# A change to a kernel

A Trainium2 kernel in raw Bass. Each change is traced through the code before it is run; then its result is given, and at the end why.

## The inputs

From the reference program:

~~~python
D_MODEL = 1024
BATCH = 1
SEQ = 256
DEPTH = 2
N_DENSE = (DEPTH + 1) // 2
N_MOE = DEPTH // 2
MLA_HEADS = 8
MLA_NOPE = 64
MLA_ROPE = 32
MLA_QK = MLA_NOPE + MLA_ROPE
MLA_V = 64
MLA_Q_RANK = D_MODEL // 4
MLA_KV_RANK = D_MODEL // 4
ROPE_BASE = 10000.0
Q_BLOCK = 128
GLA_HEADS = 4
GLA_DK = 64
GLA_DV = 128
GLA_GATE_RANK = 16
GLA_TAU = 16.0
GLA_CHUNK = 16
POOL_WINDOWS = (2, 4, 8, 16)
POOL_GROUP = 128
POOL_WIDTH = 4 * POOL_GROUP
N_BRANCH = 3
BRANCH_WIDTH = 512
D_FF = 2816
N_EXPERTS = 8
TOP_K = 2
D_EXPERT = 1408
EPS = 1e-6
IN_SPLITS = (MLA_Q_RANK, MLA_KV_RANK, MLA_ROPE,
             GLA_HEADS * GLA_DK, GLA_HEADS * GLA_DK, GLA_HEADS * GLA_DV, GLA_GATE_RANK, GLA_HEADS * GLA_DV,
             POOL_WIDTH, N_BRANCH * D_MODEL)
D_IN = sum(IN_SPLITS)
kernel_name = 'hybrid_mla_gla_pool_gated_moe'
_drawn_inputs = setup_inputs
def setup_inputs(seed: int = 0) -> dict:
    key = jax.random.key(seed)
    ks = jax.random.split(key, 32)
    f32 = jnp.float32
    def w(k, shape, fan_in):
        return jax.random.normal(k, shape, f32) * fan_in ** -0.5
    def gain(k, shape):
        return 1.0 + 0.05 * jax.random.normal(k, shape, f32)
    x = jax.random.normal(ks[0], (BATCH, SEQ, D_MODEL), f32)
    offset = jax.random.randint(ks[1], (BATCH, 1), 0, 1024, dtype=jnp.int32)
    positions = jnp.arange(SEQ, dtype=jnp.int32)[None, :] + offset
    return {
        'x': x,
        'positions': positions,
        'g_mix': gain(ks[2], (DEPTH, D_MODEL)),
        'w_in': w(ks[3], (DEPTH, D_MODEL, D_IN), D_MODEL),
        'g_cq': gain(ks[4], (DEPTH, MLA_Q_RANK)),
        'w_uq': w(ks[5], (DEPTH, MLA_Q_RANK, MLA_HEADS * MLA_QK), MLA_Q_RANK),
        'g_ckv': gain(ks[6], (DEPTH, MLA_KV_RANK)),
        'w_ukv': w(ks[7], (DEPTH, MLA_KV_RANK, MLA_HEADS * (MLA_NOPE + MLA_V)), MLA_KV_RANK),
        'g_qk_q': gain(ks[8], (DEPTH, MLA_QK)),
        'g_qk_k': gain(ks[9], (DEPTH, MLA_QK)),
        'w_gla_gate_up': w(ks[10], (DEPTH, GLA_GATE_RANK, GLA_HEADS * GLA_DK), GLA_GATE_RANK),
        'b_gla_gate': 0.1 * jax.random.normal(ks[11], (DEPTH, GLA_HEADS * GLA_DK), f32),
        'g_gla_out': gain(ks[12], (DEPTH, GLA_DV)),
        'w_pool': w(ks[13], (DEPTH, len(POOL_WINDOWS), POOL_GROUP, POOL_GROUP), POOL_GROUP),
        'pool_scale': gain(ks[14], (DEPTH, POOL_WIDTH)),
        'w_branch': w(ks[15], (DEPTH, N_BRANCH, BRANCH_WIDTH, D_MODEL), BRANCH_WIDTH),
        'w_out': w(ks[16], (DEPTH, D_MODEL, D_MODEL), D_MODEL),
        'g_ffn': gain(ks[17], (DEPTH, D_MODEL)),
        'w_ffn_gate': w(ks[18], (N_DENSE, D_MODEL, D_FF), D_MODEL),
        'w_ffn_up': w(ks[19], (N_DENSE, D_MODEL, D_FF), D_MODEL),
        'w_ffn_down': w(ks[20], (N_DENSE, D_FF, D_MODEL), D_FF),
        'w_router': w(ks[21], (N_MOE, D_MODEL, N_EXPERTS), D_MODEL),
        'w_exp_gate': w(ks[22], (N_MOE, N_EXPERTS, D_MODEL, D_EXPERT), D_MODEL),
        'w_exp_up': w(ks[23], (N_MOE, N_EXPERTS, D_MODEL, D_EXPERT), D_MODEL),
        'w_exp_down': w(ks[24], (N_MOE, N_EXPERTS, D_EXPERT, D_MODEL), D_EXPERT),
    }
def setup_inputs(seed=0):
    import zlib
    import numpy as np
    out = dict(_drawn_inputs(seed))
    spreads = {}
    factors = {'g_cq': 3.548, 'g_ckv': 2.795, 'g_qk_q': 4.46, 'g_qk_k': 4.525}
    for name, (base, spread) in spreads.items():
        noise = np.random.default_rng([zlib.crc32(name.encode()), seed]).standard_normal(out[name].shape)
        drawn = base * np.exp(spread * noise) if base else spread * noise
        out[name] = __import__('jax').numpy.asarray(drawn.astype(out[name].dtype))
    for name, factor in factors.items():
        out[name] = (out[name] * factor).astype(out[name].dtype)
    return out
~~~

## The kernel

This version passes the check below. Parts that the changes do not touch are left out, as marked.

~~~python
import concourse.bass as bass
from concourse import mybir
from contextlib import ExitStack
import numpy as np
D, T, DEPTH, P = 1024, 256, 2, 128
KD = D // P
TT = T // P
H, NOPE, ROPE, DV = 8, 64, 32, 64
QK = NOPE + ROPE
HALF = ROPE // 2
RANK = D // 4
KR = RANK // P
# ... lines 13 to 16 left out
NG = len(WINDOWS)
# ... lines 18 to 41 left out
HALF_OF = {f"{c}{g}": 2 * UNIT_LOADS.index(f"{c}{g}") for c in "GUD" for g in range(len(GROUPS))}
# ... lines 43 to 46 left out
RW = 4
BATCHES = [(0, 2), (2, 3), (5, 3)]
BATCH_IN = {1: 1, 3: 2}
BATCH_AFTER = {j: k for k, j in enumerate((7, 8, 9, 10, 13, 14, 15, 16))}
# ... lines 51 to 57 stand in the diff
    what = list(EXPERT_AFTER.get(j, ()))
    if e == 0 and j == INFO_AFTER:
        what.append(("info", 0))
    if e in BATCH_IN and j in BATCH_AFTER:
# ... lines 62 to 90 left out
    bank, n = AUX[key]
# ... lines 92 to 95 left out
PIECES = 4
# ... lines 97 to 108 left out
W_IN = {"va": (C_GV, 256), "vb": (C_GV + 256, 272), "cq": (C_Q, 256), "ckv": (C_KV, 288), "gq": (C_GQ, 256), "gk": (C_GK, 256),
# ... lines 110 to 117 left out
HALF_K = {"oga": 0, "ogb": 1}
PIECE_WORDS = {x: KD // (2 if x in HALF_K else 1) // PIECES * W_IN[x][1] if x in W_IN else 512 for x in SPLIT}
OPEN = ["oga"] + [f"g{i}" for i in range(0, 12, 2)] + ["out0", "out1"]
USED = [PIECES if x in OPEN else PIECES - 1 for x in SPLIT]
# ... lines 122 to 126 left out
def half_place(j):
    i = j // 2
    half = 0 if UNIT_LOADS[i][0] == "D" else j % 2
    same = [x for x in range(i % NSLOT, len(UNIT_LOADS), NSLOT) if half == 0 or UNIT_LOADS[x][0] != "D"]
    return half, len(same), same.index(i)
NB = 6
QUADS = [f"{a}{hf}" for a in range(TT) for hf in range(2)]
MIX_USES = (["hm00", "hm01", "va", "hm10", "hm11", "vb0", "vb1", "cq", "ckv0", "ckv1", "gq", "lt0", "lt1", "lr", "gk"]
# ... lines 135 to 138 left out
            + [f"v{v}c{c}" for v in (0, 1) for c in range(2)] + ["o3"]
            + [f"v{v}c{c}" for v in range(2, LEVELS + 1) for c in range(2)] + ["go0", "go1"]
            + [f"b0{hf}{a}" for hf in range(2) for a in range(2)] + ["b200", "b201", "yt0", "yt1", "b210", "b211"]
            + ["b100", "b101", "b110", "b111", "mt00", "mt01", "w00", "w01", "mt10", "mt11", "w10", "w11",
               "hf00", "hf10", "hf01", "hf11"])
USES = [(L, u) for L in range(DEPTH) for u in MIX_USES]
USES[5:5] = [(-1, "par")]
def place_uses():
    where, count, ends, turn = {}, [0] * NB, [], 0
    for L, name in USES:
        b, turn = turn, (turn + 1) % NB
        where[(L, name)] = (b, count[b])
        count[b] += 1
# ... lines 152 to 154 left out
USE, MIX_END = place_uses()
def hybrid_trunk(nc, A, out):
# ... lines 157 to 159 left out
    ADD, SUB, MUL, MAX, MIN = ALU.add, ALU.subtract, ALU.mult, ALU.max, ALU.min
    ctx = ExitStack()
    with ctx:
# ... lines 163 to 168 left out
        def sem(name):
            if name not in sems:
                sems[name] = ctx.enter_context(nc.semaphore(name))
            return sems[name]
        ring = sb("ring", [P, NSLOT, SLOT])
        x_tok = sb("x_tok", [P, TT, D])
        hT, = over(("hT", [P, KD, T], F32))
# ... lines 176 to 213 left out
        _, yA_hi, yA_lo = over(("scr_low", [P, 2048], F32), ("yA_hi", [P, KB, T], F32R), ("yA_lo", [P, KB, T], F32R))
# ... lines 215 to 220 left out
        mg_hi, mg_lo = over(("mg_hi", [P, KD, T], F32R), ("mg_lo", [P, KD, T], F32R))
        _, yB_hi, yB_lo = over(("qk_low", [P, 2048], F32), ("yB_hi", [P, KB, T], F32R), ("yB_lo", [P, KB, T], F32R))
        y_parts = {0: (yA_hi, yA_lo), 2: (yB_hi, yB_lo), 1: (yA_hi, yA_lo)}
        psel, _, pall = over(("psel", [P, TT, NE, CAP], F32R), ("qk_mid", [P, 512], F32), ("pall", [P, TT, NE, CAP], F32R))
# ... lines 225 to 237 left out
        ident = sb("ident", [P, P])
# ... lines 239 to 282 left out
        _, rt8, rf8, msel, wt, pos = (us[:, P + i * TT * NE:P + (i + 1) * TT * NE].rearrange("p (a e) -> p a e", a=TT)
                                       for i in range(6))
# ... lines 285 to 300 left out
        PS = ctx.enter_context(nc.psum_tensor("PS", [P, 8, 512], F32))
# ... lines 302 to 305 left out
        def use(L, name):
            b, n = USE[(L, name)]
            return PS[:, b, :], sem(f"bank_full{b}"), sem(f"bank_free{b}"), n
# ... lines 309 to 354 left out
        def rest_lo(dve, u, j):
# ... lines 356 to 358 left out
            hi, lo = split_parts(u, j)
            dve.tensor_tensor(lo, ring[:, (j // 2) % NSLOT, w0:w0 + words], hi.bitcast(F32), SUB).then_inc(sem(f"lo_ready{b}"), 1)
        def rest_half(dve, u, j, part):
# ... lines 362 to 365 left out
            hi, lo = (x[:, part * n:(part + 1) * n] for x in split_parts(u, j))
# ... lines 367 to 377 left out
        def piece_done(eng, L, name, p):
# ... lines 379 to 383 left out
            if p < PIECES - 1 or last in OPEN:
                eng.wait_ge(sem("piece_used"), sum(USED) * before + sum(USED[:y]) + p + 1)
# ... lines 386 to 390 left out
        def piece_no(L, name, p):
            return PIECES * (len(SPLIT) * L + SPLIT_NO[name]) + p
        def piece_of(L, name, p):
            n = PIECE_WORDS[name]
            s, _ = slot_of(L, name)
            return ring[:, s, p * n:(p + 1) * n], m_hi[:, p, 0:n], m_lo[:, p, 0:n]
        block = ctx.enter_context(nc.Block())
        @block.sync
        def _(sp):
            x_rows = A["x"].rearrange("b (a p) d -> p (b a) d", p=P)
            sp.dma_start(x_tok[:, 0, :], x_rows[:, 0, :]).then_inc(sem("x_in0"), 16)
# ... lines 402 to 404 left out
            def mixer_read(L, name):
                if name in SPLIT:
                    sp.wait_ge(sem("m_lo_ready"), piece_no(L, name, PIECES - 1) + 1)
# ... lines 408 to 412 left out
            def mixer_load(L, name):
                s, _ = slot_of(L, name)
                i = LOADS.index(name)
                if i == NSLOT - 1 and L == 0:
                    sp.wait_ge(use(-1, "par")[1], 1)
# ... lines 418 to 421 left out
                def put(src, cols, first=0):
                    kk = src.shape[0] // P
                    dst = ring[:, s, first:first + kk * cols].rearrange("p (k c) -> p k c", k=kk)
                    sp.dma_start(dst, kp(src)).then_inc(sem(f"slot_full{s}"), 16)
                if name == "va" and L == 0:
                    c0, cn = W_IN[name]
# ... lines 428 to 431 left out
                elif name in HALF_K:
                    c0, cn = W_IN[name]
                    kh = HALF_K[name]
                    put(w_in[L, kh * 512:(kh + 1) * 512, c0:c0 + cn], cn)
                elif name in W_IN:
                    c0, cn = W_IN[name]
# ... lines 438 to 442 left out
                elif name == "pool":
                    dst = ring[:, s, 0:NG * P].rearrange("p (g c) -> p g c", g=NG)
                    sp.dma_start(dst, A["w_pool"][L].rearrange("g p c -> p g c")).then_inc(sem(f"slot_full{s}"), 16)
# ... lines 446 to 448 left out
                elif name in GATE_LOADS:
                    j, kh = divmod(int(name[1:]), 2)
                    put(w_in[L, kh * 512:(kh + 1) * 512, C_G + j * 512:C_G + (j + 1) * 512], 512)
                else:
                    kh, c = divmod(int(name[3]), 2)
                    put(A["w_out"][L, kh * 512:(kh + 1) * 512, c * 512:(c + 1) * 512], 512)
            def unit_loads(kind, wg, wu, wd, x, uo):
                wg, wu, wd = wg[x], wu[x], wd[x]
                for i, name in enumerate(UNIT_LOADS):
# ... lines 458 to 466 left out
                    for half in range(2):
                        dst = ring[:, s, half * words:(half + 1) * words]
                        if name[0] == "D":
                            if half:
                                src = wd[g0 * P:(g0 + gn) * P, :].rearrange("(k p) c -> p k c", p=P)
                                dst = ring[:, s, 0:gn * D].rearrange("p (k c) -> p k c", k=gn)
                                sp.dma_start(dst, src).then_inc(sem(f"half_full{s}0"), 16)
                        else:
# ... lines 475 to 477 left out
                            sp.dma_start(dst.rearrange("p (k c) -> p k c", k=KD // 2), src).then_inc(sem(f"half_full{s}{half}"), 16)
            for i, name in enumerate(LOADS):
                mixer_load(0, name)
                if i == 0:
                    sp.dma_start(x_tok[:, 1, :], x_rows[:, 1, :]).then_inc(sem("x_in1"), 16)
# ... lines 483 to 509 left out
        def _(pe):
            def begin(L, name):
                bank, full, free, n = use(L, name)
                if n >= 1:
                    pe.wait_ge(free, n)
                return bank, full
# ... lines 516 to 521 left out
            def evacuated(L, name):
                _, _, free, n = use(L, name)
                pe.wait_ge(free, n + 1)
            def turn_h(L, which, a, c):
                w = 2 * L + (which == "hf")
                bank, full = begin(L, f"{which}{a}{c}")
                if w == 2 * DEPTH - 1:
                    evacuated(L, f"w{c}{a}")
                    rows = x_tok
                else:
                    pe.wait_ge(sem("xn_ready"), norm_block(w, a, c) + 1)
                    rows = xn
                for i in range(4):
                    mm = pe.transpose(bank[:, i * P:(i + 1) * P], rows[:, a, (4 * c + i) * P:(4 * c + i + 1) * P], ident[:, :])
                mm.then_inc(full, 1)
# ... lines 537 to 541 left out
            def used_piece(mm, L, name, p, full=None):
                if p < PIECES - 1 or name in OPEN:
                    mm.then_inc(sem("piece_used"), 1)
                else:
                    mm.then_inc(full, 1)
            def by_pieces(L, name, groups, x_hi=h_hi, x_lo=h_lo, k0=0, total=KD, ahead={}, opening={}):
                cols = W_IN[name][1] if name in W_IN else 512
                per = PIECE_WORDS[name] // cols
                for p in range(PIECES):
                    if p in ahead:
                        ahead[p]()
                    pe.wait_ge(sem("m_lo_ready"), piece_no(L, name, p) + 1)
                    _, hi, lo = piece_of(L, name, p)
                    hi, lo = (x.rearrange("p (k c) -> p k c", c=cols) for x in (hi, lo))
                    for g, (full, dsts) in enumerate(groups):
                        if p == 0 and g in opening:
                            opening[g]()
                        for x, (dst, c0, m, a) in enumerate(dsts):
                            for k in range(per):
                                kt = k0 + p * per + k
                                w = slice(c0, c0 + m)
                                t = slice(0, T) if a is None else slice(a * P, (a + 1) * P)
                                whi, wlo, xhi, xlo = hi[:, k, w], lo[:, k, w], x_hi[:, kt, t], x_lo[:, kt, t]
                                for y, (ww, xx) in enumerate(((whi, xhi), (whi, xlo), (wlo, xhi))):
                                    l, r = (ww, xx) if a is None else (xx, ww)
                                    mm = pe.matmul(dst, l, r, start=(kt == 0 and x == 0 and y == 0),
                                                   stop=(kt == total - 1 and y == 2), skip_group_check=True)
                        if p == PIECES - 1 and name not in OPEN and g < len(groups) - 1:
                            mm.then_inc(full, 1)
                    used_piece(mm, L, name, p, full)
            def token_after_token(L, name, dsts, fulls, x_hi=h_hi, x_lo=h_lo, k0=0, total=KD, between={}, source=None):
                cols = W_IN[name][1] if name in W_IN else 512
                per = PIECE_WORDS[name] // cols
                for a in range(TT):
                    for p in range(PIECES):
                        for ahead in between.get((a, p), ()):
                            ahead()
                        if a == 0:
                            pe.wait_ge(sem("m_lo_ready"), piece_no(L, name, p) + 1)
                        _, hi, lo = piece_of(L, name, p)
                        hi, lo = (x.rearrange("p (k c) -> p k c", c=cols) for x in (hi, lo))
                        for k in range(per):
                            kt = k0 + p * per + k
                            if source and kt % 4 == 0:
                                evacuated(L, f"{source}{a}{kt // 4}")
                            t = slice(a * P, (a + 1) * P)
                            for y, (xx, ww) in enumerate(((x_hi, hi), (x_lo, hi), (x_hi, lo))):
                                mm = pe.matmul(dsts[a], xx[:, kt, t], ww[:, k, :],
                                               start=(kt == 0 and y == 0 and (a == 0 or fulls[0] is not None)),
                                               stop=(kt == total - 1 and y == 2), skip_group_check=True)
                        if a == TT - 1:
                            used_piece(mm, L, name, p, fulls[a])
                    if a == 0 and fulls[0] is not None:
                        mm.then_inc(fulls[0], 1)
# ... lines 596 to 601 left out
            def zeros(n, b):
                for _ in range(n):
                    pe.matmul(PS[:, b, :], zb[:, :], zb[:, :].unsqueeze(1).broadcast_to([P, 4, P]), start=True, stop=True,
                              skip_group_check=True)
# ... lines 606 to 609 left out
            def parameters():
                pe.wait_ge(sem("params_in"), 16 * len(PARAMS))
                bank, full = begin(-1, "par")
                pe.transpose(bank[:, 0:NPAR], ring[0:NPAR, NSLOT - 1, 0:P], ident[0:NPAR, 0:NPAR]).then_inc(full, 1)
            def mixer(L):
# ... lines 615 to 618 left out
                token_after_token(L, "va", [bank[:, a * 256:(a + 1) * 256] for a in range(TT)], [None, full],
                                  between={(0, 2 if L else 3): [lambda: turn_h(L, "hm", 1, 0)], (1, 0): [lambda: turn_h(L, "hm", 1, 1)]}, source="hm")
                if L == 0:
                    parameters()
                groups = []
# ... lines 624 to 629 left out
                groups = []
# ... lines 631 to 665 left out
                for kh in range(2):
                    by_pieces(L, f"og{'ab'[kh]}", [(full, [(bank, 0, 512, a)]) for a, (bank, full) in enumerate(out_gates)],
                              k0=kh * KD // 2)
# ... lines 669 to 687 left out
                def gate(i, ahead={}):
                    groups = []
                    if i == 0:
                        pe.wait_ge(sem("rnb_set"), 2 * L + 1)
                    for a in range(TT):
                        groups.append((sem(f"gate_full{a}"), [(PS[:, 6 + a, :], 0, 512, a)]))
# ... lines 694 to 803 left out
                def branch(n, hf, ahead={}):
                    groups = []
                    for a in range(TT):
                        bank, full = begin(L, f"b{n}{hf}{a}")
                        groups.append((full, [(bank, 0, 512, a)]))
                    pe.wait_ge(sem("y_lo_ready"), (NBR + 1) * L + {0: 1, 2: 2, 1: 4}[n])
                    by_pieces(L, f"br{n}{hf}", groups, *y_parts[n], total=KB, ahead=ahead)
                def turn_merged(hf, tokens=range(TT)):
                    for a in tokens:
                        bank, full = begin(L, f"mt{hf}{a}")
                        pe.wait_ge(sem("merged"), 4 * L + 2 * hf + a + 1)
                        for i in range(4):
# ... lines 816 to 828 stand in the diff
                def turn_first_half():
                    turn_h(L, "hf", 0, 0), turn_h(L, "hf", 1, 0)
                branch(0, 0), branch(0, 1)
                branch(2, 0)
                turn_y()
                branch(2, 1)
                branch(1, 0)
                branch(1, 1, {2: lambda: turn_merged(0)})
                w0 = [begin(L, f"w0{a}") for a in range(TT)]
                evacuated(L, "mt00"), evacuated(L, "mt01")
                out_part(0, w0, {2: lambda: turn_merged(1, [0]), 3: lambda: turn_merged(1, [1])})
                evacuated(L, "mt10"), evacuated(L, "mt11")
                out_part(2, w0)
                w1 = [begin(L, f"w1{a}") for a in range(TT)]
                out_part(1, w1, {PIECES - 1: turn_first_half})
                out_part(3, w1)
                if L < DEPTH - 1:
                    turn_h(L, "hf", 0, 1)
            def mixer_left(L, b):
                pe.wait_ge(sem(f"bank_free{b}"), MIX_END[L][b])
            def used(mm, u, j):
                mm.then_inc(sem(f"split_used{half_buffer(u, j)[0]}"), 1)
            def parts(u, j):
                wait_hi(pe, u, j)
                wait_lo(pe, u, j)
                hi, lo = split_parts(u, j)
                if UNIT_LOADS[j // 2][0] != "D":
                    hi, lo = (x.rearrange("p (k c) -> p k c", k=KD // 2) for x in (hi, lo))
                return hi, lo
            def dense(u, first=False):
                def three(dst, whi, wlo, xhi, xlo, start, stop):
                    pe.matmul(dst, whi, xhi, start=start, stop=False, skip_group_check=True)
                    pe.matmul(dst, whi, xlo, start=False, stop=False, skip_group_check=True)
                    return pe.matmul(dst, wlo, xhi, start=False, stop=stop, skip_group_check=True)
                def down(a, j, hi, lo):
                    g0, gn = GROUPS[int(UNIT_LOADS[j // 2][1])]
                    tok = slice(a * P, (a + 1) * P)
# ... lines 866 to 871 left out
                for j in range(HALVES):
# ... lines 873 to 878 left out
                    hi, lo = parts(dense_unit(u), j)
# ... lines 880 to 893 left out
                    else:
                        up = name[0] == "U"
                        for t in range(g0, g0 + gn):
# ... lines 897 to 901 left out
                            for k in range(KD // 2):
                                kt = (j % 2) * KD // 2 + k
                                if first and j < 2 and t == g0 and k == 0:
                                    evacuated(0, f"hf0{j}"), evacuated(0, f"hf1{j}")
                                c = slice((t - g0) * P, (t - g0 + 1) * P)
                                mm = three(PS[:, tile_bank(t), up * T:(up + 1) * T], hi[:, k, c], lo[:, k, c],
                                           h_hi[:, kt, :], h_lo[:, kt, :], kt == 0, kt == KD - 1)
                            if up and j % 2 == 1 and t < g0 + gn - 1:
                                mm.then_inc(sem("tile_full"), 1)
                            if first and j == 0 and t == g0:
                                turn_h(0, "hf", 1, 1)
# ... lines 913 to 915 left out
                if not first:
                    for a in range(TT):
                        for j in range(HALVES - NSPLIT, HALVES):
                            if a == 1 and j == HALVES - 1:
                                turn_h(1, "hm", 0, 0), turn_h(1, "hm", 0, 1)
                            mm = down(a, j, *parts(dense_unit(u), j))
                            if a == 1:
# ... lines 923 to 938 stand in the diff
                dense(i)
            mixer(1)
            rank_of = PS[:, LOGIT_BANKS[0], NE:2 * NE], PS[:, LOGIT_BANKS[0], 2 * NE:3 * NE]
            totals = PS[:, LOGIT_BANKS[1], NE:2 * NE]
            idle_bank = USE[(1, "w10")][0]
            LAST_BANK = LOGIT_BANKS[1]
            pe.wait_ge(sem("tri_ready"), 1)
# ... lines 946 to 955 stand in the diff
                e0, ne = BATCHES[0]
                n = ne * CAP
                for part, rows in enumerate((htok_hi, htok_lo)):
                    done = sem(("htok_hi_ready", "htok_lo_ready")[part])
                    for a in tokens:
                        pe.wait_ge(done, a + 1 if pair < KD // 4 else TT + a + 1)
                        for i in range(2):
                            t = 2 * pair + i
                            mm = pe.matmul(PS[:, 2 * pair + part, i * n:(i + 1) * n], rows[:, a, t * P:(t + 1) * P],
                                           psel[:, a, e0:e0 + ne, :], start=(a == 0 and i == 0), stop=(a == TT - 1),
                                           skip_group_check=True)
                    if a == TT - 1:
                        mm.then_inc(sem(("first_hi_full", "first_lo_full")[part]), 1)
            def first_gathered(r, pairs):
                pe.wait_ge(sem("first_hi_copied"), KD // 2 * r + pairs)
                pe.wait_ge(sem("first_lo_copied"), KD // 2 * r + pairs)
# ... lines 972 to 975 left out
            pe.matmul(rank_of[1], tri, msel[:, 1, :], start=False, stop=True, skip_group_check=True).then_inc(sem("rank_full"), 1)
            zeros(LEAD_ZEROS[2], LAST_BANK)
# ... lines 978 to 1017 left out
            def expert(r, e, n):
# ... lines 1019 to 1046 left out
                for j in range(HALVES):
# ... lines 1048 to 1050 left out
                    hi, lo = parts(expert_unit(n), j)
# ... lines 1052 to 1108 left out
        def _(pool):
# ... lines 1110 to 1142 left out
            for L in range(DEPTH):
# ... lines 1144 to 1168 left out
                for g, w in enumerate(WINDOWS):
# ... lines 1170 to 1173 left out
                _, f, _, n = use(L, "pt7")
# ... lines 1175 to 1178 left out
            _, f, _, n = use(DEPTH - 1, "pl1")
# ... lines 1180 to 1182 left out
                               channel_multiplier=-1).then_inc(sem("tri_ready"), 1)
            y = out.rearrange("b (a p) d -> p (b a) d", p=P)
            for a in range(TT):
                for c in range(2):
                    _, _, free, n = use(DEPTH - 1, f"w{c}{a}")
                    pool.wait_ge(free, n + 1)
                pool.dma_start(y[:, a, :], x_tok[:, a, :]).then_inc(sem("residual_out"), 16)
            pool.wait_ge(sem("residual_out"), 16 * TT)
            def rows_added(r):
                pool.wait_ge(sem("rows_known"), r + 1)
                for e in range(NE):
                    n = r * NE + e
                    pool.wait_ge(sem("first_ready"), n + 1)
# ... lines 1196 to 1217 left out
        def _(act):
            rows = ring[:, NSLOT - 1, 0:P]
            act.dma_start(gain, A["g_mix"][0:1, :].broadcast_to([P, D])).then_inc(sem("gain_in"), 16)
# ... lines 1221 to 1228 left out
            def full(L, name):
                bank, f, free, n = use(L, name)
                act.wait_ge(f, n + 1)
                return bank, free
            def freed(L, name):
                _, _, free, n = use(L, name)
                act.wait_ge(free, n + 1)
# ... lines 1236 to 1239 left out
            def split(L, name, pieces=range(PIECES)):
                s, r = slot_of(L, name)
                if (L, name) == (0, "va") and max(pieces) < PIECES // 2:
# ... lines 1243 to 1245 left out
                for p in pieces:
                    piece_done(act, L, name, p)
                    raw, hi, _ = piece_of(L, name, p)
                    act.activation(hi, raw, ACT.Copy).then_inc(sem("m_hi_ready"), 1)
            FIRST, LAST = range(PIECES - 1), [PIECES - 1]
            def load_gain(w):
                act.dma_start(gain, A[("g_mix", "g_ffn")[w % 2]][w // 2:w // 2 + 1, :].broadcast_to([P, D])).then_inc(sem("gain_in"), 16)
            def squared(w, a):
# ... lines 1254 to 1257 left out
                act.activation(squares, x_tok[:, a, :], ACT.Square, accum_out=ssn[:, a:a + 1]).then_inc(sem("squared"), 1)
            def roots(w):
                act.wait_ge(sem("squared"), 2 * w + 2)
                act.activation(inv_rms(w), ssn[:, :], ACT.Sqrt, bias=eps[:, 0:1], scale=1.0 / D).then_inc(sem("rn_ready"), 1)
            def high(w, a, c):
# ... lines 1263 to 1269 stand in the diff
            def token_high(a, c):
                d = slice(c * 512, (c + 1) * 512)
                act.wait_ge(sem("xn_ready"), norm_block(2 * DEPTH - 1, a, c) + 1)
                act.activation(htok_hi[:, a, d], xn[:, a, d], ACT.Copy).then_inc(sem("htok_hi_ready"), 1)
            def spread(w):
                act.wait_ge(sem("rnb_full"), w + 1)
                act.activation(rnb[:, :], PS[:, 6, 0:T], ACT.Copy).then_inc(sem("rnb_set"), 1)
            def mixer(L):
# ... lines 1278 to 1285 left out
                if L == 0:
                    bank, free = full(-1, "par")
                    act.activation(par[:, :], bank[:, 0:NPAR], ACT.Copy).then_inc(free, 1)
                    freed(-1, "par")
                    c = PCOL["g_qk_q"]
                    act.activation(par[NOPE:QK, c:c + 2 * DEPTH], ones[NOPE:QK, 0:2 * DEPTH], ACT.Copy).then_inc(sem("gains_ready"), 1)
# ... lines 1292 to 1309 left out
                for a in range(TT):
# ... lines 1311 to 1313 left out
                    act.activation(krt[:, 0, a, :], bank[:, RANK:RANK + ROPE], ACT.Copy, scale=inv_rms(w, a)).then_inc(sem("kr_in"), 1)
                act.wait_ge(sem("latent_inverse"), L + 1)
                for a in range(TT):
                    bank, free = full(L, f"ckv{a}")
                    act.activation(latn[:, a, RANK:2 * RANK], bank[:, 0:RANK], ACT.Copy, scale=rl[:, 2 + a:3 + a]).then_inc(free, 1)
# ... lines 1319 to 1363 left out
                for x in QUADS:
                    a, hf = int(x[0]), int(x[1])
                    bank, free = full(L, f"tq{x}")
                    act.activation(q[:, 4 * hf:4 * hf + 4, a * P:(a + 1) * P], bank[0:QK, :].rearrange("p (h t) -> p h t", h=4),
                                   ACT.Copy, scale=pcol("g_qk_q", L, QK)).then_inc(free, 1)
# ... lines 1369 to 1427 left out
                def turned(h):
# ... lines 1429 to 1432 left out
                    act.activation(PT[:, h % 2, :], bank[:, 0:3 * P], ACT.Copy).then_inc(free, 1)
                def values(i):
                    bank, free = full(L, f"o{i}")
                    act.activation(ys[:, i, :], bank[:, 0:T], ACT.Copy).then_inc(free, 1)
# ... lines 1437 to 1468 left out
                split(L, "out3", FIRST)
                high(w + 1, 0, 0), high(w + 1, 1, 0)
                split(L, "out3", LAST)
                if L == DEPTH - 1:
                    token_high(0, 0), token_high(1, 0)
                for j in range(2):
                    round_hi(act, (L, 0), j, L, 0)
# ... lines 1476 to 1481 stand in the diff
                round_hi(act, (L, 0), 2, L, 0)
                if L < DEPTH - 1:
                    load_gain(w + 2)
# ... lines 1485 to 1487 left out
            def dense(u, first=False):
                def gate_up(g):
# ... lines 1490 to 1494 left out
                    act.activation(hid_hi[:, g0:g0 + gn, :], hidf[:, 0:gn, :], ACT.Copy).then_inc(sem("hid_hi_ready"), 1)
                for j in range(HALVES):
                    for _, g in DENSE_AFTER.get(j - NSPLIT, ()):
# ... lines 1498 to 1515 left out
            def first_tokens(r, pair):
                e0, ne = BATCHES[0]
                act.wait_ge(sem("first_hi_full"), KD // 2 * r + pair + 1)
# ... lines 1519 to 1521 left out
            def rows_out(r, e, n):
# ... lines 1523 to 1532 left out
                act.activation(ye[0:CAP, e % 2, 0:512], PS[0:CAP, 6, :], ACT.Copy, scale=rw[0:CAP, e:e + 1]).then_inc(sem("first_ready"), 1)
            def expert(r, e, n):
                for j in range(HALVES + 1):
                    if j == ESPLIT - 1 and e > 0:
                        rows_out(r, e - 1, n - 1)
                    for what, g in high_after(e, j - ESPLIT):
# ... lines 1539 to 1548 left out
                        elif what == "tr":
# ... lines 1550 to 1552 left out
                            act.activation(hdT_hi[:, g0:g0 + gn, :], PS[:, 4 + b, 0:gn * CAP].rearrange("p (k c) -> p k c", k=gn),
                                           ACT.Copy).then_inc(sem("hdT_hi_ready"), 1)
# ... lines 1555 to 1558 left out
            def one_pass(r):
# ... lines 1560 to 1562 left out
                if isinstance(r, int):
# ... lines 1564 to 1567 left out
                    act.wait_ge(sem("rn_set"), 2 * DEPTH)
                    act.activation(rsp[:, :, 0], inv_rms(2 * DEPTH - 1), ACT.Copy).then_inc(sem("rsp_ready"), 1)
# ... lines 1570 to 1582 left out
        def _(dve):
            step = Chain(dve, sem("dve_step"))
            def full(L, name):
                bank, f, free, n = use(L, name)
                dve.wait_ge(f, n + 1)
                return bank, free
            def freed(L, name):
                _, _, free, n = use(L, name)
                dve.wait_ge(free, n + 1)
# ... lines 1592 to 1630 left out
            def rope_factors():
                dve.wait_ge(sem("rope_tables"), 1)
                dve.wait_ge(sem("grope_in"), 16 * 2 * DEPTH)
# ... lines 1634 to 1661 left out
            def gained(w, a, c):
# ... lines 1663 to 1666 left out
                dve.tensor_tensor(xn[:, a, d], x_tok[:, a, d], gain[:, d], MUL).then_inc(sem("xn_ready"), 1)
# ... lines 1668 to 1691 left out
            def split(L, name, pieces=range(PIECES)):
                for p in pieces:
                    dve.wait_ge(sem("m_hi_ready"), piece_no(L, name, p) + 1)
                    raw, hi, lo = piece_of(L, name, p)
                    dve.tensor_tensor(lo, raw, hi.bitcast(F32), SUB).then_inc(sem("m_lo_ready"), 1)
            FIRST, LAST = range(PIECES - 1), [PIECES - 1]
            def mixer(L):
# ... lines 1699 to 1881 left out
                def y_low(n):
                    i = (0, 2).index(n)
                    dve.wait_ge(sem("y_hi_ready"), 2 * L + i + 1)
                    hi, lo = y_parts[n]
# ... lines 1886 to 1930 left out
                def yt_low(a):
                    bank, free = full(L, f"yt{a}")
                    hi, lo = (y[:, :, a * P:(a + 1) * P] for y in y_parts[1])
                    dve.wait_ge(sem("yt_hi_ready"), 2 * L + a + 1)
                    dve.scalar_tensor_tensor(lo, bank.rearrange("p (h t) -> p h t", t=P), pcol("g_gla_out", L),
                                             hi.bitcast(F32), MUL, SUB).then_inc(free, 1)
                    freed(L, f"yt{a}")
                    dve.engine_nop().then_inc(sem("y_lo_ready"), 1)
                def gated(n, m):
# ... lines 1940 to 1942 left out
                    dst = merged[:, a, hf * 512:(hf + 1) * 512] if n == 0 else g
                    dve.scalar_tensor_tensor(dst, g, 1.0, bank, ADD, MUL).then_inc(free, 1)
                def merge(n, m):
                    hf, a = divmod(m, 2)
                    g = gates[:, 2 * n + hf, a, :]
                    dst = merged[:, a, hf * 512:(hf + 1) * 512]
                    freed(L, f"b{n}{hf}{a}")
                    ins = dve.tensor_tensor(dst, dst, g, ADD)
# ... lines 1951 to 1954 left out
                def merged_low(m):
                    hf, a = divmod(m, 2)
                    bank, free = full(L, f"mt{hf}{a}")
                    y = (slice(None), slice(4 * hf, 4 * hf + 4), slice(a * P, (a + 1) * P))
                    dve.wait_ge(sem("mg_hi_ready"), 4 * L + m + 1)
                    dve.tensor_tensor(mg_lo[y], bank.rearrange("p (k t) -> p k t", t=P), mg_hi[y].bitcast(F32), SUB).then_inc(free, 1)
# ... lines 1961 to 1967 left out
                yt_low(0), yt_low(1)
                split(L, "br10", [0]), merge(2, 0), split(L, "br10", [1]), merge(2, 1), split(L, "br10", [2, 3])
                gated(2, 2), split(L, "br11", [0]), gated(2, 3), split(L, "br11", [1]), merge(2, 2)
# ... lines 1971 to 1976 stand in the diff
                    dve.scalar_tensor_tensor(x, bank, 0.5, x, MUL, ADD).then_inc(free, 1)
                    freed(L, f"w{c}{a}")
                split(L, "out0", [0])
# ... lines 1980 to 1987 left out
                x_plus(0, 0)
                split(L, "out1", LAST)
                x_plus(0, 1)
                gained(w + 1, 0, 0), gained(w + 1, 1, 0)
                split(L, "out3", FIRST)
                if L < DEPTH - 1:
                    low(w + 1, 0, 0), low(w + 1, 1, 0)
                    split(L, "out3", LAST)
                else:
                    split(L, "out3", LAST)
                    token_low(0, 0), token_low(1, 0)
                if L < DEPTH - 1:
                    rest_lo(dve, (L, 0), 0)
                x_plus(1, 0), gained(w + 1, 0, 1)
                if L == DEPTH - 1:
# ... lines 2003 to 2010 stand in the diff
                    rest_half(dve, (L, 0), 1, 1)
                if L < DEPTH - 1:
                    low(w + 1, 0, 1)
# ... lines 2014 to 2080 left out
            def first_tokens(r, pair):
                e0, ne = BATCHES[0]
                dve.wait_ge(sem("first_lo_full"), KD // 2 * r + pair + 1)
# ... lines 2084 to 2142 left out
            def most_rows():
                step(dve.tensor_tensor(rsm[:, 0:2], rt8[:, :, 1], rt8[:, :, 0], SUB))
                inverse(2 * DEPTH - 1)
                dve.tensor_tensor(rsm[:, 0:2], rsm[:, 0:2], inv_rms(2 * DEPTH - 1), MUL).then_inc(sem("logit_gap"), 1)
                dve.wait_ge(sem("rsp_ready"), 1)
                dve.tensor_tensor(rsp[:, :, 1], inv_rms(2 * DEPTH - 1), rsp[:, :, 0].bitcast(F32), SUB).then_inc(sem("rsp_ready"), 1)
# ... lines 2149 to 2207 left out
        self.eng, self.sem, self.n = eng, sem, 0
# ... lines 2209 to 2232 left out
~~~

## The check

Each version is built for the chip and then run in the instruction-level simulator with its race detector on. The run must end, and the outputs must be finite and agree with the reference within bounds. A version can fail by a data race, a semaphore race, a deadlock, NaN or inf, wrong values, a read of memory that it has not written, or a refusal by the build. The simulator fills memory that was never written with NaN and refuses most reads of bytes that still belong to an earlier tile. The race detector takes semaphore waits and drains, with what follows from them, as order. Queue order serves between TensorE's matmuls and transposes, except in the row-tile case below; on another engine it does not order a compute instruction's write after an earlier compute instruction's read, whatever the distance. It also counts as data races, when nothing orders them, two engines on one PSUM bank and 32-partition quadrant, reads included; two matmuls from different row tiles of one tiling mode into one bank and quadrant; and two Pool instructions in which different Q7 cores both read or both write the same 16 partitions, the cores being counted from each operand's start partition. A wait on an engine's compute instruction covers its earlier compute instructions. Most reads of SBUF or PSUM bytes last written under another tensor's name are refused, padding included.

## Change 1, to the kernel above

~~~diff
--- before.py
+++ after.py
@@ -51,7 +51,7 @@
 TSLOTS = 5
 LOGIT_BANKS = (6, 7)
 EARLY, EARLY_PAIRS = 4, 3
-LEAD_ZEROS = (3, 3, 2)
+LEAD_ZEROS = (2, 2, 2)
 DB = 4
 ROWS_DONE = NE + 1
 def expert_after(e, j):
@@ -816,13 +816,30 @@
                             mm = pe.transpose(bank[:, i * P:(i + 1) * P],
                                               merged[:, a, (4 * hf + i) * P:(4 * hf + i + 1) * P], ident[:, :])
                         mm.then_inc(full, 1)
+                def last_out(opened):
+                    between = {(1, 1): [lambda: turn_h(L, "hf", 0, 1), lambda: logits(0, 0, 4)],
+                               (1, 2): [lambda: logits(0, 4, 8)], (1, 3): [lambda: logits(1, 0, 4)]}
+                    for step, (a, c0, n) in enumerate(((0, 0, 512), (1, 0, 256), (1, 256, 256))):
+                        dst, full = opened[a]
+                        for p in range(PIECES):
+                            for ahead in between.get((step, p), ()):
+                                ahead()
+                            if step == 0:
+                                pe.wait_ge(sem("m_lo_ready"), piece_no(L, "out3", p) + 1)
+                            _, hi, lo = piece_of(L, "out3", p)
+                            t, w = slice(a * P, (a + 1) * P), slice(c0, c0 + n)
+                            for y, (xx, ww) in enumerate(((mg_hi, hi), (mg_lo, hi), (mg_hi, lo))):
+                                mm = pe.matmul(dst[:, w], xx[:, 4 + p, t], ww[:, w], start=False,
+                                               stop=(p == PIECES - 1 and y == 2), skip_group_check=True)
+                            if step == 2 and p < PIECES - 1:
+                                mm.then_inc(sem("piece_used"), 1)
+                        mm.then_inc(sem("last_half_full") if step == 1 else full, 1)
                 def out_part(m, opened, ahead={}):
                     kh, c = divmod(m, 2)
-                    if m == 3:
-                        token_after_token(L, "out3", [b for b, _ in opened], [f for _, f in opened], mg_hi, mg_lo, 4,
-                                          between={} if L < DEPTH - 1 else {
-                                              (1, 1): [lambda: turn_h(L, "hf", 0, 1), lambda: logits(0, 0)],
-                                              (1, 2): [lambda: logits(0, 1)], (1, 3): [lambda: logits(1, 0)]})
+                    if m == 3 and L == DEPTH - 1:
+                        last_out(opened)
+                    elif m == 3:
+                        token_after_token(L, "out3", [b for b, _ in opened], [f for _, f in opened], mg_hi, mg_lo, 4)
                     else:
                         by_pieces(L, f"out{m}", [(f, [(b, 0, 512, a)]) for a, (b, f) in enumerate(opened)], mg_hi, mg_lo, 4 * kh,
                                   ahead=ahead)
@@ -923,16 +940,31 @@
                                 used(mm, dense_unit(u), j)
                         if a == 0:
                             mm.then_inc(sem("down_full"), 1)
-            def logits(a, c):
-                if c == 0:
+            def logits(a, k0, k1):
+                if k0 == 0:
                     pe.wait_ge(sem(f"gate_free{a}"), gate_no(2, 0))
                     pe.wait_ge(sem("router_ready"), 1)
-                evacuated(1, f"hf{a}{c}")
-                for i in range(4 * c, 4 * c + 4):
+                if (a, k1) == (TT - 1, 6):
+                    pe.wait_ge(sem("last_turned_read"), 1)
+                else:
+                    evacuated(1, f"hf{a}{k0 // 4}")
+                for i in range(k0, k1):
                     mm = pe.matmul(PS[:, LOGIT_BANKS[a], 0:NE], hT[:, i, a * P:(a + 1) * P], wr[:, i, :],
                                    start=(i == 0), stop=(i == KD - 1))
-                if c:
+                if k1 == KD:
                     mm.then_inc(sem("logits_full"), 1)
+            def turn_last():
+                bank, full = begin(1, "hf11")
+                for i in range(4):
+                    if i == 0:
+                        pe.wait_ge(sem("last_half_added"), 1)
+                    if i == 2:
+                        zeros(LEAD_ZEROS[0], USE[(1, "w10")][0])
+                        evacuated(1, "w11")
+                    mm = pe.transpose(bank[:, i * P:(i + 1) * P], x_tok[:, 1, (4 + i) * P:(5 + i) * P], ident[:, :])
+                    if i == 1:
+                        mm.then_inc(sem("last_half_turned"), 1)
+                mm.then_inc(full, 1)
             mixer(0)
             dense(0, first=True)
             with pe.Fori(1, NDENSE) as i:
@@ -946,10 +978,10 @@
             pe.wait_ge(sem("msel_ready"), 1)
             pe.matmul(rank_of[1], ones[:, :], msel[:, 0, :], start=True, stop=False, skip_group_check=True)
             pe.matmul(rank_of[0], tri, msel[:, 0, :], start=False, stop=True, skip_group_check=True).then_inc(sem("rank_full"), 1)
-            zeros(LEAD_ZEROS[0], idle_bank)
-            turn_h(1, "hf", 1, 1)
+            turn_last()
+            logits(1, 4, 6)
             zeros(LEAD_ZEROS[1], idle_bank)
-            logits(1, 1)
+            logits(1, 6, 8)
             for b in range(NB):
                 mixer_left(1, b)
             def first_gather(r, pair, tokens):
@@ -1263,7 +1295,9 @@
                 bank, free = full(w // 2, f"{('hm', 'hf')[w % 2]}{a}{c}")
                 x = bank.rearrange("p (k t) -> p k t", t=P)
                 k = slice(4 * c, 4 * c + 4)
-                if w == 2 * DEPTH - 1:
+                if w == 2 * DEPTH - 1 and (a, c) == (1, 1):
+                    act.activation(hT[:, 6:8, a * P:(a + 1) * P], x[:, 2:4, :], ACT.Copy).then_inc(free, 1)
+                elif w == 2 * DEPTH - 1:
                     act.activation(hT[:, k, a * P:(a + 1) * P], x, ACT.Copy).then_inc(free, 1)
                 else:
                     act.activation(h_hi[:, k, a * P:(a + 1) * P], x, ACT.Copy).then_inc(sem("h_hi_ready"), 1)
@@ -1476,6 +1510,11 @@
                 high(w + 1, 0, 1)
                 if L == DEPTH - 1:
                     token_high(0, 1)
+                if L == DEPTH - 1:
+                    act.wait_ge(sem("last_half_turned"), 1)
+                    bank, _, _, _ = use(L, "hf11")
+                    act.activation(hT[:, 4:6, P:2 * P], bank[:, 0:2 * P].rearrange("p (k t) -> p k t", t=P), ACT.Copy)\
+                       .then_inc(sem("last_turned_read"), 1)
                 high(w + 1, 1, 1)
                 if L == DEPTH - 1:
                     token_high(1, 1)
@@ -1971,6 +2010,17 @@
                 split(L, "br11", [2]), merge(2, 3)
                 gated(1, 0), merge(1, 0), gated(1, 1), merge(1, 1)
                 split(L, "br11", [3])
+                def first_of_last():
+                    dve.wait_ge(sem("last_half_full"), 1)
+                    bank, _, _, _ = use(L, "w11")
+                    x = x_tok[:, 1, 512:768]
+                    dve.scalar_tensor_tensor(x, bank[:, 0:256], 0.5, x, MUL, ADD).then_inc(sem("last_half_added"), 1)
+                def rest_of_last():
+                    bank, free = full(L, "w11")
+                    x = x_tok[:, 1, 768:D]
+                    dve.scalar_tensor_tensor(x, bank[:, 256:512], 0.5, x, MUL, ADD).then_inc(free, 1)
+                    freed(L, "w11")
+                    dve.wait_ge(sem("last_half_added"), 1)
                 def x_plus(c, a):
                     bank, free = full(L, f"w{c}{a}")
                     x = x_tok[:, a, c * 512:(c + 1) * 512]
@@ -2003,8 +2053,11 @@
                     rest_lo(dve, (L, 0), 0)
                     token_low(0, 1)
                     chosen(0)
+                    first_of_last()
                     rest_half(dve, (L, 0), 1, 0)
-                x_plus(1, 1)
+                    rest_of_last()
+                else:
+                    x_plus(1, 1)
                 gained(w + 1, 1, 1)
                 if L == DEPTH - 1:
                     placed(0), selected(0, *BATCHES[0])
~~~

### Trace

1. Hunks in the diff's order.
- `LEAD_ZEROS` changes from `(3, 3, 2)` to `(2, 2, 2)`, the number of filler matmuls.
- PE `last_out` is new and replaces `token_after_token` for out3 in layer 1. It touches banks w10 and w11, `piece_used`, `last_half_full` (new) and the two `full` semaphores.
- `logits(a, k0, k1)` takes a k range and may wait on `last_turned_read` (new).
- `turn_last` is new. It writes bank hf11, reads `x_tok[:, 1, 512:1024]`, waits `last_half_added` (new) and increments `last_half_turned` (new).
- The PE tail calls `turn_last`, `logits(1, 4, 6)`, zeros, then `logits(1, 6, 8)`.
- ACT `high` for the last block copies only `hT[:, 6:8]`, and a new ACT copy fills `hT[:, 4:6, P:2 * P]`.
- DVE `first_of_last` and `rest_of_last` are new and replace `x_plus(1, 1)` in layer 1.

2. Filler. `zeros(LEAD_ZEROS[0], USE[(1, "w10")][0])` goes to the w10 bank. `MIX_USES` ends w10, w11, hf00, hf10, hf01, hf11, and `turn` advances modulo NB = 6, so these six uses lie in six different banks b to b+5. The w10 bank is free by then: `turn_h(L, "hf", 0, 1)` calls `evacuated(L, "w10")` earlier on PE. Fewer fillers change time only.

3. `last_out` arithmetic. `PIECE_WORDS["out3"]` is 512, so a piece is one 512-column k tile; `xx[:, 4 + p, t]` takes k tiles 4, 5, 6, 7 for p = 0 to 3. That matches k0 = 4 in the old call. `start=False` throughout is right because out1 (kh = 0, c = 1) opened both banks at kt = 0. Step 0 covers a = 0 with columns 0:512, step 1 a = 1 with 0:256, step 2 a = 1 with 256:512. All columns are covered once.

4. Semaphore counts in `last_out`. out3 is not in `OPEN`, so `USED` expects 3 for it; step 2 increments `piece_used` at p = 0, 1, 2. After step 0, `full` of w10 rises; after step 1, `last_half_full` rises to 1; after step 2, `full` of w11 rises. Each is incremented once per use, and the counts agree.

5. Is bank w11 touched by two engines at once? `for step, (a, c0, n) in enumerate(((0, 0, 512), (1, 0, 256), (1, 256, 256)))` with `dst, full = opened[a]` gives steps 1 and 2 the same bank, that of w11 (512 fp32, one 2 KiB bank). Step 1 ends with `last_half_full` = 1. PE then goes directly into step 2: the key (2, p) is not in `between`, `if step == 0` guards the only wait, so twelve matmuls write `dst[:, 256:512]` on 128 partitions with no wait in front.

6. On DVE, `dve.wait_ge(sem("last_half_full"), 1)` releases `scalar_tensor_tensor(x, bank[:, 0:256], ...)`, a read of the same bank on all four quadrants. Its columns are disjoint from step 2's, but the Trainium skill's PSUM page says a collision is by bank and quadrant, not by address, disjoint columns included. What could order the two? The read before step 2 would need a PE wait on `last_half_added`; PE first waits on that in `turn_last`, after step 2. Step 2 before the read would need DVE to wait for w11's `full`; that wait stands in `rest_of_last`, after the read.

7. Could the preceding `chosen(0)` carry such a wait? Its body is left out. What it plainly needs is the logits of token tile 0, whose last part, `logits(0, 4, 8)`, is issued at (1, 2), ahead of step 2. The `first_of_last` wait is on an increment made before step 2, and no printed line makes DVE wait for step 2 before this read. The pair is unordered.

8. `turn_last`, same question. `begin(1, "hf11")` opens one bank. At i = 1 the transpose increments `last_half_turned`; ACT then runs `act.activation(hT[:, 4:6, P:2 * P], bank[:, 0:2 * P]...)`, reading columns 0:256 of that bank. PE meanwhile reaches i = 2, with zeros on another bank and `evacuated(1, "w11")`, and transposes into `bank[:, 256:384]`. The w11 release comes from DVE's `rest_of_last`, which does not wait on ACT's copy. PE waits on `last_turned_read` only in `logits(1, 4, 6)`, after all four transposes. This is a second unordered ACT read against a PE write in one bank.

9. Deadlock check. DVE: `chosen(0)`, then `first_of_last`, needing step 1 of PE. PE's step 1 needs hf00, hf10 and hf01 copied by ACT, which come before ACT's new wait; `turn_h(L, "hf", 0, 1)` needs only w10 evacuated by `x_plus(1, 0)`, earlier on DVE. PE's `turn_last` needs `msel_ready` from `chosen(0)` and `last_half_added`. ACT's wait on `last_half_turned` is met by i = 1, which has no need of ACT's later work. `rest_of_last` comes after `rest_half` for half 1, whose high half `round_hi` issues on ACT in the printed loop before the new wait. `logits(1, 6, 8)` waits on hf11's release, given by ACT `high(1, 1)`. No cycle shows in the printed lines.

10. Values and operands. `hT[:, 4:6]` comes from the new copy and `hT[:, 6:8]` from `x[:, 2:4, :]`, columns 256:512 of the bank, so k tiles 4 to 7 are all written before `logits(1, 4, 6)` and `logits(1, 6, 8)`. Start occurs at i = 0 and stop at i = 7. The DVE instruction has one PSUM tensor input and one SBUF input, which is legal. `x_tok[:, 1, 512:768]` is written before `last_half_added`, then read by PE transposes 0 and 1; 768:1024 is covered by `evacuated(1, "w11")`.

11. Weighing. Arithmetic, counts and progress hold. Two places split one PSUM bank by columns between PE writes and another engine's read. The first met is bank w11, step 2 against `first_of_last`; the second is bank hf11. Neither has an ordering wait in either direction, and an order-based detector flags them on any schedule. The forecast is a data race of the bank-conflict kind.

Verdict before the run: it fails with a data race (chance of passing: 4 in 100).

### Result

The version failed with a data race.

~~~text
PsumBankConflict: PSUM bank conflict (core 0): DVE READ(PS) and the earlier PE WRITE(PS) both use PSUM bank 0, partitions 0-31, and nothing orders them: the earlier instruction is PE instruction #3798 and engine DVE is only synchronized with PE instructions through #3786.
Prior Instruction I-5211 :  PE Matmult out=[dt.float32@PS_set+256:[[4096, 128], [1, 256]]] in=[dt.float32r@m_lo_set+1984:[[2304, 128], [1, 256]], dt.float32r@mg_hi_set+1920:[[2048, 128], [1, 128]]] start_tensor_calc=False stop_tensor_calc=True tile_size=(128, 128) tile_position=(0, 0)  update:S[bank_full0]++1
Current Instruction I-17208 : DVE TensorScalarPtr wait:S[last_half_full]>=1 out=[dt.float32@x_tok_set+1536:[[2048, 128], [1, 256]]] in=[dt.float32@PS_set:[[4096, 128], [1, 256]], 0.5, dt.float32@x_tok_set+1536:[[2048, 128], [1, 256]]] op0=AluOpType.mult reverse0=False op1=AluOpType.add reverse1=False apply_transpose=False is_tensor_scalar_addr=False is_scalar_tensor_tensor=True is_tensor_tensor_scan=False negate_second_output=False  update:S[last_half_added]++1
~~~

## Trying a fix

Steps 5 and 6 found it: #3798 ends step 2, the twelve matmuls after #3786, while the DVE read waits only on `last_half_full`. PE must await `last_half_added` before step 2. Step 8's twin, in `hf11`, needs `last_turned_read` before transpose 2.

~~~diff
--- before.py
+++ after.py
@@ -827,4 +827,6 @@
                             if step == 0:
                                 pe.wait_ge(sem("m_lo_ready"), piece_no(L, "out3", p) + 1)
+                            elif step == 2 and p == 0:
+                                pe.wait_ge(sem("last_half_added"), 1)
                             _, hi, lo = piece_of(L, "out3", p)
                             t, w = slice(a * P, (a + 1) * P), slice(c0, c0 + n)
@@ -961,4 +963,5 @@
                     if i == 2:
                         zeros(LEAD_ZEROS[0], USE[(1, "w10")][0])
+                        pe.wait_ge(sem("last_turned_read"), 1)
                         evacuated(1, "w11")
                     mm = pe.transpose(bank[:, i * P:(i + 1) * P], x_tok[:, 1, (4 + i) * P:(5 + i) * P], ident[:, :])
~~~

Each bank's first-half read now lies between the PE writes that release it and those that follow. No semaphore count changes. The risk is a cycle: DVE reaching its read synchronized only through #3786 shows that it needed nothing of step 2, and ACT's copy likely needs nothing after transpose 1. The early write of `hT[:, 4:6]` may still hide an overlap fault in left-out lines. A pass is likely. Chance of passing: 87 in 100.

The patched version passed the check.

The pass confirms that both waits together leave no race and no cycle; the patched version was not run on a chip. The `hf11` wait was not tested alone, so that fault rests on the code. The halves still share their banks, and the waits now order the accesses. This gives up the overlap of step 2 with the DVE read: step 2 now also stands behind `chosen(0)`. Separate banks for the two halves could keep it, if a bank is free, which the printed lines do not settle. The forecast's view of ACT's needs guessed at left-out lines.

## Why change 1 failed

The deciding rule, in the check's text and on the Trainium skill's PSUM page, is bank and quadrant; disjoint columns do not help. The first kernel's `x_plus(1, 1)` waited for w11's `full`, after all the bank's matmuls.

A chip is harmed whenever the accesses overlap: the PSUM page measured TensorE writes against VectorE reads at disjoint columns raising `PSUM_COLLISION`, with wrong data mostly read.

The trace in hindsight. The forecast was right. Steps 5 and 6 decided it.

Step 7 rested on the unseen body of `chosen(0)`; the failing run settles that nothing there ordered the pair. Step 9's "`msel_ready` from `chosen(0)`" also guesses at an unprinted producer. The failing run stopped too early to settle the deadlock reasoning; the patched version ran to its end, with two waits more on PE.

Step 8's second fault was never reported, since the first conflict came earlier, and the patched version guards it with `pe.wait_ge(sem("last_turned_read"), 1)` before the third transpose. The pass also bears out the arithmetic and counts of steps 3, 4 and 10.

To carry over. When a change lets a reader start on half of a PSUM bank early, check that the writer's next instruction into that bank and quadrant is ordered after the read, directly or through other waits, or that the two accesses use different banks or quadrants.
